# A change to a kernel

A Trainium2 kernel in Tile. Each change is traced through the code before it is run; then its result is given, and at the end why.

## The inputs

From the reference program:

~~~python
D_MODEL = 1024
BATCH = 1
SEQ = 512
DEPTH = 2
CTX_LEN = 256
GRID_W = 64
N_MIXERS = 3
EXPAND = 2
D_INNER = EXPAND * D_MODEL
EPS = 1e-6
DIFF_DH = 64
DIFF_VDH = 2 * DIFF_DH
DIFF_HEADS = D_INNER // DIFF_VDH
ATTN_QBLOCK = 128
ROPE_THETA = 10000.0
NA_DH = 64
NA_HEADS = D_INNER // NA_DH
NA_WIN_H = 8
NA_WIN_W = 16
NA_QCB = NA_WIN_W
NA_BAND = 2 * NA_WIN_W
NA_NCB = GRID_W // NA_QCB
MLSTM_HEADS = 4
MLSTM_DH = D_INNER // MLSTM_HEADS
MLSTM_CONV = 4
MLSTM_CONV_PAD = (2, 1)
QKV_BLOCK = 4
QKV_NBLK = D_INNER // QKV_BLOCK
MLSTM_CHUNK = 64
kernel_name = "hybrid_diffattn_natten_mlstm_prefix_dit"
F32 = jnp.float32
_drawn_inputs = setup_inputs
def setup_inputs(seed: int = 0) -> dict:
    key = jax.random.key(seed)
    ks = iter(jax.random.split(key, 48))
    def nrm(shape, s):
        return jax.random.normal(next(ks), shape, F32) * s
    D, E = D_MODEL, D_INNER
    n_a = len(range(0, DEPTH, N_MIXERS))
    n_b = len(range(1, DEPTH, N_MIXERS))
    n_c = len(range(2, DEPTH, N_MIXERS))
    f_bias = jnp.linspace(3.0, 6.0, MLSTM_HEADS, dtype=F32) + nrm((n_c, 2, MLSTM_HEADS), 0.1)
    i_bias = nrm((n_c, 2, MLSTM_HEADS), 0.1)
    return {
        "x": nrm((BATCH, SEQ, D), 1.0),
        "c": nrm((BATCH, D), 1.0),
        "ctx": nrm((BATCH, CTX_LEN, D), 1.0),
        "c_ctx": nrm((D,), 1.0),
        "mod_w": nrm((DEPTH, D, 3 * D), 0.5 * D ** -0.5),
        "mod_b": nrm((DEPTH, 3 * D), 0.02),
        "norm_g": 1.0 + nrm((DEPTH, D), 0.02),
        "a_w_in": nrm((n_a, D, 4 * E), D ** -0.5),
        "a_w_out": nrm((n_a, E, D), E ** -0.5),
        "a_qn_g": 1.0 + nrm((n_a, DIFF_DH), 0.02),
        "a_kn_g": 1.0 + nrm((n_a, DIFF_DH), 0.02),
        "a_lam": nrm((n_a, 4, DIFF_DH), 0.1),
        "a_subln_g": 1.0 + nrm((n_a, DIFF_VDH), 0.02),
        "b_w_in": nrm((n_b, D, 4 * E), D ** -0.5),
        "b_w_out": nrm((n_b, E, D), E ** -0.5),
        "b_qn_g": 1.0 + nrm((n_b, NA_DH), 0.02),
        "b_kn_g": 1.0 + nrm((n_b, NA_DH), 0.02),
        "b_rpb": nrm((n_b, NA_HEADS, 2 * NA_WIN_H - 1, 2 * NA_WIN_W - 1), 0.1),
        "c_w_in": nrm((n_c, D, 3 * E), D ** -0.5),
        "c_conv_w": nrm((n_c, MLSTM_CONV, E), MLSTM_CONV ** -0.5),
        "c_conv_b": nrm((n_c, E), 0.02),
        "c_wq": nrm((n_c, QKV_NBLK, QKV_BLOCK, QKV_BLOCK), QKV_BLOCK ** -0.5),
        "c_wk": nrm((n_c, QKV_NBLK, QKV_BLOCK, QKV_BLOCK), QKV_BLOCK ** -0.5),
        "c_wv": nrm((n_c, QKV_NBLK, QKV_BLOCK, QKV_BLOCK), QKV_BLOCK ** -0.5),
        "c_gate_w": nrm((n_c, 2, 3 * E, 2 * MLSTM_HEADS), (3 * E) ** -0.5),
        "c_gate_b": jnp.concatenate([i_bias, f_bias], axis=-1),
        "c_mhn_g": 1.0 + nrm((n_c, E), 0.02),
        "c_skip": 1.0 + nrm((n_c, E), 0.02),
        "c_w_out": nrm((n_c, E, D), E ** -0.5),
    }
def setup_inputs(seed=0):
    import zlib
    import numpy as np
    out = dict(_drawn_inputs(seed))
    spreads = {}
    factors = {'mod_b': 3.383,
     'norm_g': 8.0,
     'a_qn_g': 8.0,
     'a_kn_g': 8.0,
     'a_lam': 8.0,
     'a_subln_g': 8.0,
     'b_qn_g': 8.0,
     'b_kn_g': 8.0,
     'b_rpb': 8.0}
    for name, (base, spread) in spreads.items():
        noise = np.random.default_rng([zlib.crc32(name.encode()), seed]).standard_normal(out[name].shape)
        drawn = base * np.exp(spread * noise) if base else spread * noise
        out[name] = jnp.asarray(drawn.astype(out[name].dtype))
    for name, factor in factors.items():
        out[name] = (out[name] * factor).astype(out[name].dtype)
    return out
~~~

## The kernel

This version passes the check below. Parts that the changes do not touch are left out, as marked.

~~~python
import math
from contextlib import ExitStack
import concourse.bass as bass
import concourse.tile as tile
from concourse import mybir
from concourse.masks import make_identity
F32 = mybir.dt.float32
F32R = mybir.dt.float32r
AF = mybir.ActivationFunctionType
ALU = mybir.AluOpType
AX = mybir.AxisListType
PSUM = bass.MemoryType.PSUM
DRAM = bass.MemoryType.DRAM
P = 128
D = 1024
KT = 8
NG = 16
EPS = 1e-6
LAM_INIT = 0.8 - 0.6 * math.exp(-0.3 * 0)
BIG = 1e30
# ... lines 21 to 28 stand in the diff
    def tile(self, shape, dtype, name, tag):
        return self.pool.tile(shape, dtype, name=name, tag=tag, bufs=BUFS.get(tag, 2))
class K:
    def __init__(self, tc, A):
        self.tc, self.nc, self.A = tc, tc.nc, A
    def setup(self, es):
        tc, nc, A = self.tc, self.nc, self.A
        self.cst = es.enter_context(tc.tile_pool(name="cst", bufs=1))
        self.sb = Pool(es.enter_context(tc.tile_pool(name="sb", bufs=2)))
        self.dr = es.enter_context(tc.tile_pool(name="dr", bufs=1, space=DRAM))
        self.pj = es.enter_context(tc.tile_pool(name="pj", bufs=2, space=PSUM))
        self.pm = es.enter_context(tc.tile_pool(name="pm", bufs=3, space=PSUM))
# ... lines 41 to 47 stand in the diff
        nc.vector.memset(self.ones, 1.0)
        self.mhalf = c.tile([P, 16], F32, name="mhalf")
# ... lines 50 to 114 stand in the diff
                if j == 0:
                    nc.scalar.activation(u[:, j, :], u[:, j, :], AF.Identity, bias=b[:, k : k + 1], scale=a[:, k : k + 1])
                else:
                    nc.vector.tensor_scalar(u[:, j, :], u[:, j, :], a[:, k : k + 1], b[:, k : k + 1], ALU.mult, ALU.add)
            nc.scalar.copy(hi[:, k2, :], u)
            nc.vector.tensor_tensor(lo[:, k2, :], u, hi[:, k2, :], ALU.subtract)
        return hi, lo
    def split_w(self, src, shape):
        nc, sb = self.nc, self.sb
        raw = sb.tile(shape, F32, name="wraw", tag="wraw")
        nc.sync.dma_start(raw, src)
        hi = sb.tile(shape, F32R, name="whi", tag="whi")
        lo = sb.tile(shape, F32R, name="wlo", tag="wlo")
# ... lines 128 to 130 left out
    def load_w(self, name, g):
        return [self.split_w(self.A[name][g, q], [P, 2, 512]) for q in range(4)]
    def project(self, W, u, j, lo_c=0, hi_c=512):
        nc = self.nc
        ps = self.pj.tile([P, 512], F32, name="pj", tag="pj")
# ... lines 136 to 138 left out
        for kt in range(KT):
# ... lines 140 to 146 left out
        nc, sb = self.nc, self.sb
        nh = nq // 64
        sq = sb.tile([P, nq], F32, name="sqk", tag="sq")
        nc.scalar.activation(sq, ps[:, 256 - nq : 256], AF.Square)
        ss = sb.tile([P, nh], F32, name="ssk", tag="ss")
        nc.vector.tensor_reduce(ss, sq.rearrange("p (h d) -> p h d", d=64), AX.X, ALU.add)
        nc.gpsimd.tensor_scalar(ss, ss, 1.0 / 64, EPS, ALU.mult, ALU.add)
        rs = sb.tile([P, nh], F32, name="rsk", tag="rs")
# ... lines 155 to 166 left out
    def q_transposed(self, qds):
        nc = self.nc
        pq = self.pm.tile([P, 2, 256], F32, name="pq", tag="m")
        for h in range(2):
            for j in range(2):
                nc.tensor.transpose(pq[:, h, j * P : j * P + P], qds[j][:, h].rearrange("p a d -> p (a d)"), self.ident)
        qT = self.sb.tile([P, 2, 2, 256], F32R, name="qT", tag="qT")
        nc.scalar.copy(qT[:, 0], pq)
        nc.vector.tensor_tensor(qT[:, 1], pq, qT[:, 0], ALU.subtract)
        return qT
    def k_transposed(self, ks, KS, half):
        nc = self.nc
        pk = self.pm.tile([P, 256], F32, name="pk", tag="m")
        for j in range(2):
            nc.tensor.transpose(pk[:, j * P : j * P + P], ks[j], self.ident)
        s = slice(half * 256, half * 256 + 256)
        nc.scalar.copy(KS[0:64, 0, s], pk[0:64])
        nc.scalar.copy(KS[64:128, 1, s], pk[64:128])
        nc.vector.tensor_tensor(KS[64:128, 0, s], pk[0:64], KS[0:64, 0, s], ALU.subtract)
        nc.vector.tensor_tensor(KS[0:64, 1, s], pk[64:128], KS[64:128, 1, s], ALU.subtract)
    def gate_z(self, pz, dst, mul=None, scale=None):
        nc, sb = self.nc, self.sb
        th = sb.tile([P, P], F32, name="th", tag="th")
        nc.scalar.activation(th, pz, AF.Tanh, scale=0.5)
# ... lines 191 to 195 left out
    def rope(self, ps, t):
        nc, sb = self.nc, self.sb
        v = ps[:, 0:256].rearrange("p (s h d) -> p s h d", s=2, h=2)
        t1 = sb.tile([P, 256], F32, name="t1", tag="t1")
        t2 = sb.tile([P, 256], F32, name="t2", tag="t2")
# ... lines 201 to 203 left out
        for s in range(2):
            o, i = (a[:, s * P : s * P + P].rearrange("p (h t d) -> p h t d", h=2, t=2) for a in (t2, ps))
            w = self.rs_[:, t, s].rearrange("p (t d) -> p t d", t=2).unsqueeze(1).broadcast_to([P, 2, 2, 32])
            nc.vector.tensor_tensor(o, i[:, :, ::-1, :], w, ALU.mult)
        nc.gpsimd.tensor_tensor(t1, t1, t2, ALU.add)
# ... lines 209 to 216 stand in the diff
        gs = sb.tile([P, 2, 128], F32, name="gqs", tag="t2")
        nc.sync.dma_start(g, A["again"][0:1].broadcast_to([P, 2, 128]))
        nc.sync.dma_start(gs, A["again"][1:2].broadcast_to([P, 2, 128]))
# ... lines 220 to 229 stand in the diff
        nc.sync.dma_start(lv, A["lam"].unsqueeze(0).broadcast_to([P, 4, 64]))
        lt = sb.tile([P, 2, 64], F32, name="lt", tag="th")
        ls = c.tile([P, 2], F32, name="ls")
        nc.vector.tensor_tensor(lt, lv[:, 0:4:2], lv[:, 1:4:2], ALU.mult)
        nc.vector.tensor_reduce(ls, lt, AX.X, ALU.add)
        le = c.tile([P, 2], F32, name="le")
        nc.scalar.activation(le, ls, AF.Exp)
# ... lines 237 to 246 stand in the diff
            Z = sb.tile([P, 2, P], F32, name="Z", tag="Z")
            for j in range(2):
                ps = self.project(W, U[half], j)
                rs = self.qk_rstd(ps, 256)
                if half == 0:
                    t1 = sb.tile([P, 256], F32, name="t1", tag="t1")
                    nc.vector.tensor_tensor(t1, ps[:, 0:256], self.gctx, ALU.mult)
                else:
                    t1 = self.rope(ps, (half - 1) * 2 + j)
                nc.scalar.copy(V[:, 0, j], ps[:, 256:384])
                nc.vector.tensor_tensor(V[:, 1, j], ps[:, 256:384], V[:, 0, j], ALU.subtract)
                self.gate_z(ps[:, 384:512], Z[:, j], mul=self.subg)
                qd = sb.tile([P, 2, 2, 64], F32, name="qd", tag="qd")
                self.put_q(t1[:, 0:128], rs[:, 0:2], qd)
                k = sb.tile([P, P], F32, name="kk", tag="kk")
# ... lines 262 to 271 stand in the diff
        for half in range(3):
            nk = 256 if half == 0 else 768
            nt = nk // P
            qT = G["q"][half]
            wT = [sb.tile([P, 2, 2, 256], F32R, name="wTa", tag="wT") for _ in range(nt // 2)]
            l0sq = sb.tile([P, 2], F32, name="l0sq", tag="l0sq")
            for j in range(2):
# ... lines 279 to 285 stand in the diff
                                             start=(i == 0), stop=(i == 1))
                nm = sb.tile([P, 2], F32, name="nm", tag="nm")
                nc.vector.tensor_reduce(nm, S[:, :, 0:nk], AX.X, ALU.max, negate=True)
                p = sb.tile([P, 2, nk], F32, name="pexp", tag="x8")
                l = sb.tile([P, 2], F32, name="l", tag="l")
                for h in range(2):
                    nc.scalar.activation(p[:, h], S[:, h, 0:nk], AF.Exp, bias=nm[:, h : h + 1], accum_out=l[:, h : h + 1])
                r1 = sb.tile([P, 1], F32, name="r1", tag="r1")
                nc.vector.reciprocal(r1, l[:, 1:2])
                sc = sb.tile([P, 1], F32, name="sc", tag="sc")
# ... lines 296 to 301 stand in the diff
                    for i in range(nb):
                        nc.tensor.transpose(pw[:, i], p[:, 0, (b0 + i) * P : (b0 + i) * P + P], self.ident)
                    for i0 in range(0, nb, 2):
                        w = wT[(b0 + i0) // 2]
# ... lines 306 to 348 stand in the diff
            t = sb.tile([P, 2, 704], F32, name=f"pp{i}", tag="x8")
# ... lines 350 to 359 stand in the diff
            for j in range(2):
                if half == 0:
                    ps = self.project(W, U[half], j, 128, 384)
                    rs = self.qk_rstd(ps, 128)
                    t1 = sb.tile([P, 256], F32, name="t1", tag="t1")
                    nc.vector.tensor_tensor(t1[:, 128:256], ps[:, 128:256], self.gb[:, 128:256], ALU.mult)
                    rk = rs
                else:
                    ps = self.project(W, U[half], j)
                    rs = self.qk_rstd(ps, 256)
                    t1 = sb.tile([P, 256], F32, name="t1", tag="t1")
                    nc.vector.tensor_tensor(t1, ps[:, 0:256], self.gb, ALU.mult)
                    rk = rs[:, 2:4]
                    qd = sb.tile([P, 2, 2, 64], F32, name="qd", tag="qd")
                    self.put_q(t1[:, 0:128], rs[:, 0:2], qd)
                    qds.append(qd)
                    if j == 0:
                        Z = sb.tile([P, 2, P], F32, name="Zb", tag="Z")
                        G["z"].append(Z)
                    self.gate_z(ps[:, 384:512], Z[:, j])
                k = sb.tile([P, P], F32, name="kk", tag="kk")
                self.put_k(t1[:, 128:256], rk, k)
                ks.append(k)
                pv = ps[:, 256:384].rearrange("p (h d) -> p h d", d=64)
# ... lines 384 to 457 stand in the diff
        po = self.pm.tile([P, 4, P], F32, name="pob", tag="m")
        for n in range(4):
            nc.tensor.transpose(po[:, n], pair[:, n * P : n * P + P], self.ident)
        y = sb.tile([P, 4, P], F32, name="yb", tag="y")
        nc.vector.tensor_tensor(y.rearrange("p n (h d) -> p n h d", h=2), po.rearrange("p n (h d) -> p n h d", h=2),
                                rl.unsqueeze(3).broadcast_to([P, 4, 2, 64]), ALU.mult)
        for i in range(2):
            nc.gpsimd.tensor_tensor(y[:, 2 * i : 2 * i + 2], y[:, 2 * i : 2 * i + 2], G["z"][i], ALU.mult)
        py = self.pm.tile([P, 512], F32, name="pyb", tag="m")
        for n in range(4):
            nc.tensor.transpose(py[:, n * P : n * P + P], y[:, n], self.ident)
        yT = sb.tile([P, 512], F32, name="yTb", tag="yT")
# ... lines 470 to 556 stand in the diff
        "x", "c", "ctx", "c_ctx", "mod_w", "mod_b", "norm_g", "a_w_in", "a_w_out", "a_qn_g", "a_kn_g", "a_lam",
        "a_subln_g", "b_w_in", "b_w_out", "b_qn_g", "b_kn_g", "b_rpb")}
    x = a["x"][0].reshape(8, 64, 1024).transpose(1, 0, 2).reshape(512, 1024)
    tok = np.concatenate([a["ctx"][0], x], axis=0)
    xT = np.ascontiguousarray(tok.reshape(3, 256, 8, 128).transpose(0, 3, 2, 1))
# ... lines 562 to 574 left out
    row, col = (t % 8).astype(np.float32), (t // 8).astype(np.float32)
# ... lines 576 to 586 left out
    rpb = a["b_rpb"][0]
# ... lines 588 to 595 left out
    mask = np.zeros((128, 3, 32, 8), np.float32)
    for geo, (n, start) in enumerate(((0, 0), (1, 8), (3, 32))):
        q = n * 16 + qc
        ws = np.clip(q - 8, 0, 48)
        kc = start + np.arange(32)
        v = (kc[None] >= ws[:, None]) & (kc[None] < ws[:, None] + 16)
        mask[:, geo] = np.where(v, 0.0, BIG)[:, :, None]
    f = lambda z: np.ascontiguousarray(z.astype(np.float32))
# ... lines 604 to 610 stand in the diff
        "wb": w_in(a["b_w_in"][0]),
        "wo0": w_out(a["a_w_out"][0]),
        "wo1": w_out(a["b_w_out"][0]),
        "cos": f(cos), "sin": f(sin),
        "again": np.ascontiguousarray(again), "bgain": np.ascontiguousarray(bgain),
# ... lines 616 to 626 left out
    A = {n: nc.dram_tensor(n, a.shape, mybir.dt.from_np(a.dtype), kind="ExternalInput").ap() for n, a in arrays.items()}
# ... lines 628 to 634 left out
~~~

## The check

Each version is built for the chip and then run in the instruction-level simulator with its race detector on. The run must end, and the outputs must be finite and agree with the reference within bounds. A version can fail by a data race, a semaphore race, a deadlock, NaN or inf, wrong values, a read of memory that it has not written, or a refusal by the build. The simulator fills memory that was never written with NaN and refuses most reads of bytes that still belong to an earlier tile. Tile gives a tile its slot at its first write; tiles of one tag take their slots in the order in which the code first writes them, while other ready work may be reordered; a deadlock over slots is found when the kernel is built. The race detector takes semaphore waits and drains, with what follows from them, as order. Queue order serves between TensorE's matmuls and transposes, except in the row-tile case below; on another engine it does not order a compute instruction's write after an earlier compute instruction's read, whatever the distance. It also counts as data races, when nothing orders them, two engines on one PSUM bank and 32-partition quadrant, reads included; two matmuls from different row tiles of one tiling mode into one bank and quadrant; and two Pool instructions in which different Q7 cores both read or both write the same 16 partitions, the cores being counted from each operand's start partition. A wait on an engine's compute instruction covers its earlier compute instructions. Most reads of SBUF or PSUM bytes last written under another tensor's name are refused, padding included.

## Change 1, to the kernel above

~~~diff
--- before.py
+++ after.py
@@ -21,8 +21,8 @@
 LATS = (1, 2)
 def bc(ap, shape):
     return ap.broadcast_to(shape)
-BUFS = dict(x8=2, wraw=2, whi=5, wlo=5, u=6, wT=4, qT=4, K=2, V=4, Z=4, ss=4, rs=4, nm=4,
-            oT=1, y=1, yT=1, sq=1, th=1, t2=1, braw=1)
+BUFS = dict(x8=2, wraw=2, whi=5, wlo=5, u=6, wT=4, qT=4, K=2, V=6, Z=4, ss=4, rs=4, nm=4,
+            oT=1, y=1, yT=1, sq=1, th=1, t2=1, braw=1, tab=1, tab2=1)
 class Pool:
     def __init__(self, pool):
         self.pool = pool
@@ -41,7 +41,6 @@
         c = self.cst
         self.yd = [self.dr.tile([3, 4, P, 4, 256], F32, name=f"yd{i}") for i in range(2)]
         self.h1d = self.dr.tile([2, P, KT, 256], F32, name="h1d")
-        self.cv = {}
         self.ident = c.tile([P, P], F32, name="ident")
         make_identity(nc, self.ident)
         self.ones = c.tile([P, P], F32, name="ones")
@@ -50,65 +49,96 @@
         nc.vector.memset(self.mhalf, -0.5)
     def load_vecs(self):
         nc, A = self.nc, self.A
-        out = []
+        self.vecs = []
         for v in range(2):
-            t = self.sb.tile([P, D], F32, name=f"cv{v}", tag="x8")
+            t = self.sb.tile([P, D], F32, name=f"cv{v}", tag="bm")
             nc.sync.dma_start(t, A["cvec"][v : v + 1, :].broadcast_to([P, D]))
-            th = self.sb.tile([P, D], F32, name=f"cvt{v}", tag="wraw")
+            th = self.sb.tile([P, D], F32, name=f"cvt{v}", tag="wT")
             nc.scalar.activation(th, t, AF.Tanh, scale=0.5)
             nc.vector.scalar_tensor_tensor(th, th, 1.0, t, ALU.add, ALU.mult)
             nc.vector.tensor_scalar(t, th, 0.5, None, ALU.mult)
-            out.append(t)
-        return out
-    def mod_init(self, layer):
+            self.vecs.append(t)
+    def mod_init(self):
         nc, A, c = self.nc, self.A, self.cst
-        mb = c.tile([P, 24], F32, name=f"mb{layer}")
-        nc.sync.dma_start(mb, A["modb"][layer])
-        ng = c.tile([P, KT], F32, name=f"ng{layer}")
-        nc.sync.dma_start(ng, A["normg"][layer])
-        e = [c.tile([P, 24], F32, name=f"e{layer}_{v}") for v in range(2)]
-        return dict(mb=mb, ng=ng, e=e, layer=layer)
-    def mod_chunk(self, m, ch, vecs, which=(0, 1), pool=False):
+        self.e, self.mb, self.ng = [], [], []
+        for layer in range(2):
+            mb = c.tile([P, 24], F32, name=f"mb{layer}")
+            nc.sync.dma_start(mb, A["modb"][layer])
+            ng = c.tile([P, KT], F32, name=f"ng{layer}")
+            nc.sync.dma_start(ng, A["normg"][layer])
+            self.mb.append(mb)
+            self.ng.append(ng)
+            self.e.append(c.tile([P, 24, 2], F32, name=f"e{layer}"))
+    def mod_first(self):
+        nc, A, c, sb = self.nc, self.A, self.cst, self.sb
+        x = c.tile([P, KT, 2], F32, name="cT")
+        nc.sync.dma_start(x, A["cvecT"])
+        s = c.tile([P, KT, 2], F32, name="csT")
+        nc.scalar.activation(s, x, AF.Tanh, scale=0.5)
+        nc.vector.scalar_tensor_tensor(s, s, 1.0, x, ALU.add, ALU.mult)
+        nc.vector.tensor_scalar(s, s, 0.5, None, ALU.mult)
+        for cb in (2, 3, 0, 1):
+            ps = self.pj.tile([2, 512], F32, name="pmod", tag="pj")
+            for q in range(4):
+                w = sb.tile([P, 2, 512], F32, name="modw", tag=("qT", "wT")[q % 2])
+                nc.sync.dma_start(w, A["modw0"][cb, q])
+                for i in range(2):
+                    kt = 2 * q + i
+                    nc.tensor.matmul(ps, s[:, kt], w[:, i], start=(kt == 0), stop=(kt == KT - 1))
+            row = sb.tile([2, 512], F32, name="erow", tag="yT")
+            nc.vector.tensor_copy(row, ps)
+            pe = self.pm.tile([P, 4, 2], F32, name="pe", tag="m")
+            for i in range(4):
+                nc.tensor.transpose(pe[:, i], row[:, i * P : i * P + P], self.ident[0:2, 0:2])
+            nc.vector.tensor_copy(self.e[0][:, 4 * cb : 4 * cb + 4], pe)
+    def mod_chunk(self, layer, ch):
         nc, A = self.nc, self.A
         w = self.sb.tile([P, D], F32, name="modw", tag="wraw")
-        nc.sync.dma_start(w, A["modw"][m["layer"], ch])
-        for v in which:
+        nc.sync.dma_start(w, A["modw"][layer * 24 + ch - 16])
+        for v in range(1 if layer == 1 and ch >= 16 else 2):
             junk = self.sb.tile([P, D], F32, name="mjunk", tag="wT")
             nc.vector.tensor_tensor_reduce(
-                out=junk, in0=w, in1=vecs[v], op0=ALU.mult, op1=ALU.add,
-                scale=1.0, scalar=0.0, accum_out=m["e"][v][:, ch : ch + 1])
-    def mod_finish(self, m, v, part):
+                out=junk, in0=w, in1=self.vecs[v], op0=ALU.mult, op1=ALU.add,
+                scale=1.0, scalar=0.0, accum_out=self.e[layer][:, ch, v : v + 1])
+    def mod_finish(self, layer, v, part):
         nc, c = self.nc, self.cst
         s = slice(8 * part, 8 * part + 8)
-        r = c.tile([P, KT], F32, name=f"mod{m['layer']}_{v}_{part}")
-        nc.vector.tensor_tensor(r, m["e"][v][:, s], m["mb"][:, s], ALU.add)
+        r = c.tile([P, KT], F32, name=f"mod{layer}_{v}_{part}")
+        nc.vector.tensor_tensor(r, self.e[layer][:, s, v], self.mb[layer][:, s], ALU.add)
         if part == 1:
-            nc.vector.scalar_tensor_tensor(r, r, 1.0, m["ng"], ALU.add, ALU.mult)
+            nc.vector.scalar_tensor_tensor(r, r, 1.0, self.ng[layer], ALU.add, ALU.mult)
         return r
-    def make_u(self, x, a, b):
-        nc, sb = self.nc, self.sb
+    def norm_stats(self, x):
+        nc, sb = self.nc, self.sb
+        acc = sb.tile([P, 256], F32, name="nacc", tag="t1")
         ss = self.pm.tile([P, 256], F32, name="ss", tag="m")
+        part = sb.tile([P, 4, 256], F32, name="npart", tag="wT")
         for kp in range(4):
-            sq = sb.tile([P, 2, 256], F32, name="sq", tag="bm")
+            sq = sb.tile([P, 2, 256], F32, name="sq", tag="pb")
             nc.scalar.activation(sq, x[:, 2 * kp : 2 * kp + 2, :], AF.Square)
-            for j in range(2):
-                nc.tensor.matmul(ss, self.ones, sq[:, j, :], start=(kp == 0 and j == 0), stop=(kp == 3 and j == 1))
+            nc.vector.tensor_tensor(part[:, kp], sq[:, 0], sq[:, 1], ALU.add)
+        nc.vector.tensor_tensor(part[:, 0:2], part[:, 0:2], part[:, 2:4], ALU.add)
+        nc.vector.tensor_tensor(acc, part[:, 0], part[:, 1], ALU.add)
+        nc.tensor.matmul(ss, self.ones, acc, start=True, stop=True)
         v = sb.tile([P, 256], F32, name="nv", tag="t1")
         nc.vector.tensor_scalar(v, ss, 1.0 / D, EPS, ALU.mult, ALU.add)
-        r = sb.tile([P, 256], F32, name="nr", tag="qd")
+        r = sb.tile([P, 256], F32, name="nr", tag="sq")
         nc.vector.reciprocal(r, v)
-        s = sb.tile([P, 256], F32, name="ns", tag="sq")
+        s = sb.tile([P, 256], F32, name="ns", tag="qd")
         nc.scalar.activation(s, r, AF.Sqrt)
         t = sb.tile([P, 256], F32, name="nt", tag="t2")
         nc.vector.tensor_tensor(t, s, s, ALU.mult)
         nc.vector.tensor_tensor(t, t, v, ALU.mult)
         nc.vector.tensor_scalar(t, t, -0.5, 1.5, ALU.mult, ALU.add)
         nc.vector.tensor_tensor(s, s, t, ALU.mult)
+        return s
+    def make_u(self, x, s, a, b):
+        nc, sb = self.nc, self.sb
         hi = sb.tile([P, KT, 256], F32R, name="uhi", tag="u")
         lo = sb.tile([P, KT, 256], F32R, name="ulo", tag="u")
         for kp in range(4):
             k2 = slice(2 * kp, 2 * kp + 2)
-            u = sb.tile([P, 2, 256], F32, name="uf", tag="bm")
+            u = sb.tile([P, 2, 256], F32, name="uf", tag="pb")
             nc.vector.tensor_tensor(u, x[:, k2, :], s.unsqueeze(1).broadcast_to([P, 2, 256]), ALU.mult)
             for j in range(2):
                 k = 2 * kp + j
@@ -209,8 +239,8 @@
         return t1
     def a_tables(self):
         nc, A, c, sb = self.nc, self.A, self.cst, self.sb
-        self.rc = c.tile([P, 4, 2, 64], F32, name="rc")
-        self.rs_ = c.tile([P, 4, 2, 64], F32, name="rs_")
+        tab = sb.tile([P, 2, 4, 2, 64], F32, name="tab", tag="tab")
+        self.rc, self.rs_ = tab[:, 0], tab[:, 1]
         nc.sync.dma_start(self.rc, A["cos"])
         nc.sync.dma_start(self.rs_, A["sin"])
         g = sb.tile([P, 2, 128], F32, name="gq", tag="t1")
@@ -220,10 +250,10 @@
         for t in range(4):
             nc.vector.tensor_tensor(self.rc[:, t], self.rc[:, t], g[:, :, 0:64], ALU.mult)
             nc.vector.tensor_tensor(self.rs_[:, t], self.rs_[:, t], gs[:, :, 0:64], ALU.mult)
-        self.gctx = c.tile([P, 256], F32, name="gctx")
+        tab2 = sb.tile([P, 384], F32, name="tab2", tag="tab2")
+        self.gctx, self.subg = tab2[:, 0:256], tab2[:, 256:384]
         nc.vector.tensor_scalar(self.gctx[:, 0:128], g[:, 0], 0.125, None, ALU.mult)
         nc.vector.tensor_copy(self.gctx[:, 128:256], g[:, 1])
-        self.subg = c.tile([P, P], F32, name="subg")
         nc.sync.dma_start(self.subg, A["subg"].broadcast_to([P, P]))
         nc.vector.tensor_scalar(self.subg, self.subg, 0.5 * (1.0 - LAM_INIT), None, ALU.mult)
         lv = sb.tile([P, 4, 64], F32, name="lv", tag="sq")
@@ -237,10 +267,10 @@
         self.nlam = c.tile([P, 1], F32, name="nlam")
         nc.vector.tensor_tensor(self.nlam, le[:, 1:2], le[:, 0:1], ALU.subtract)
         nc.vector.tensor_scalar(self.nlam, self.nlam, -LAM_INIT, None, ALU.add)
-    def a_project(self, g, U, W):
+    def a_project(self, G, U, W):
         nc, sb = self.nc, self.sb
         KS = sb.tile([P, 2, 768], F32R, name="KS", tag="K")
-        G = dict(KS=KS, q={}, v={}, z={})
+        G.update(KS=KS, q={}, v={}, z={})
         for half in range(3):
             qds, ks = [], []
             V = sb.tile([P, 2, 2, P], F32R, name="V", tag="V")
@@ -262,10 +292,11 @@
                 self.put_k(t1[:, 128:256], rs[:, 2:4], k)
                 qds.append(qd)
                 ks.append(k)
-            G["q"][half] = self.q_transposed(qds)
-            self.k_transposed(ks, KS, half)
-            G["v"][half], G["z"][half] = V, Z
-        return G
+                if j == 1:
+                    G["q"][half] = self.q_transposed(qds)
+                    self.k_transposed(ks, KS, half)
+                    G["v"][half], G["z"][half] = V, Z
+                yield
     def a_attend(self, g, G):
         nc, sb = self.nc, self.sb
         KS = G["KS"]
@@ -279,7 +310,6 @@
                 S = self.psS.tile([P, 2, 768], F32, name="S", tag="S")
                 for h in range(2):
                     pieces = [(0, 256)] if half == 0 else [(0, 512), (512, 768)] if h == 0 else [(0, 256), (256, 768)]
-                    base = 0 if half == 0 else 0
                     for a, b in pieces:
                         for i in range(2):
                             nc.tensor.matmul(S[:, h, a:b], qT[:, i, h, j * P : j * P + P], KS[:, h, a:b],
@@ -296,6 +326,8 @@
                 nc.vector.scalar_tensor_tensor(sc, l[:, 0:1], self.nlam, r1, ALU.mult, ALU.mult)
                 nc.vector.tensor_tensor(l0sq[:, j : j + 1], l[:, 0:1], l[:, 0:1], ALU.mult)
                 nc.vector.scalar_tensor_tensor(p[:, 0], p[:, 1], sc, p[:, 0], ALU.mult, ALU.add)
+                self.flush()
+                yield
                 for b0 in range(0, nt, 4):
                     nb = min(4, nt - b0)
                     pw = self.pm.tile([P, 4, P], F32, name="pw", tag="m")
@@ -306,43 +338,51 @@
                         qs = slice(j * P, j * P + P)
                         nc.scalar.copy(w[:, 0, :, qs], pw[:, i0 : i0 + 2])
                         nc.vector.tensor_tensor(w[:, 1, :, qs], pw[:, i0 : i0 + 2], w[:, 0, :, qs], ALU.subtract)
-            o = self.pm.tile([P, 256], F32, name="oT", tag="m")
-            for kt in range(nt):
-                V, w = G["v"][kt // 2], wT[kt // 2]
-                i = kt % 2
-                nc.tensor.matmul(o, V[:, 0, i], w[:, 0, i], start=(kt == 0), stop=False)
-                nc.tensor.matmul(o, V[:, 0, i], w[:, 1, i], start=False, stop=False)
-                nc.tensor.matmul(o, V[:, 1, i], w[:, 0, i], start=False, stop=(kt == nt - 1))
-            oT = sb.tile([P, 256], F32, name="oTs", tag="oT")
-            nc.scalar.copy(oT, o)
-            po = self.pm.tile([P, 2, P], F32, name="po", tag="m")
-            for j in range(2):
-                nc.tensor.transpose(po[:, j], oT[:, j * P : j * P + P], self.ident)
-            ms = sb.tile([P, 2], F32, name="ms", tag="ms")
-            for j in range(2):
-                jk = sb.tile([P, P], F32, name="jk", tag="th")
-                nc.scalar.activation(jk, po[:, j], AF.Square, accum_out=ms[:, j : j + 1])
-            nc.gpsimd.tensor_scalar(ms, ms, 1.0 / P, None, ALU.mult)
-            nc.gpsimd.tensor_scalar(l0sq, l0sq, EPS, None, ALU.mult)
-            nc.gpsimd.tensor_tensor(ms, ms, l0sq, ALU.add)
-            nc.gpsimd.tensor_tensor(ms, ms, self.mhalf[:, 0:2], ALU.pow)
-            y = sb.tile([P, 2, P], F32, name="y", tag="y")
-            for j in range(2):
-                nc.vector.scalar_tensor_tensor(y[:, j], po[:, j], ms[:, j : j + 1], G["z"][half][:, j], ALU.mult, ALU.mult)
-            py = self.pm.tile([P, 256], F32, name="py", tag="m")
-            for j in range(2):
-                nc.tensor.transpose(py[:, j * P : j * P + P], y[:, j], self.ident)
-            yT = sb.tile([P, 256], F32, name="yT", tag="yT")
-            nc.scalar.copy(yT, py)
-            nc.sync.dma_start(self.yd[0][half, g // 4, :, g % 4, :], yT)
+                if j == 1:
+                    o = self.pm.tile([P, 256], F32, name="oT", tag="m")
+                    for kt in range(nt):
+                        V, w = G["v"][kt // 2], wT[kt // 2]
+                        i = kt % 2
+                        nc.tensor.matmul(o, V[:, 0, i], w[:, 0, i], start=(kt == 0), stop=False)
+                        nc.tensor.matmul(o, V[:, 0, i], w[:, 1, i], start=False, stop=False)
+                        nc.tensor.matmul(o, V[:, 1, i], w[:, 0, i], start=False, stop=(kt == nt - 1))
+                    oT = sb.tile([P, 256], F32, name="oTs", tag="oT")
+                    nc.scalar.copy(oT, o)
+                    self.pending = lambda a=(g, G, half, oT, l0sq): self.a_post(*a)
+    def flush(self):
+        if self.pending:
+            self.pending()
+            self.pending = None
+    def a_post(self, g, G, half, oT, l0sq):
+        nc, sb = self.nc, self.sb
+        po = self.pm.tile([P, 2, P], F32, name="po", tag="m")
+        for j in range(2):
+            nc.tensor.transpose(po[:, j], oT[:, j * P : j * P + P], self.ident)
+        ms = sb.tile([P, 2], F32, name="ms", tag="ms")
+        for j in range(2):
+            jk = sb.tile([P, P], F32, name="jk", tag="th")
+            nc.scalar.activation(jk, po[:, j], AF.Square, accum_out=ms[:, j : j + 1])
+        nc.gpsimd.tensor_scalar(ms, ms, 1.0 / P, None, ALU.mult)
+        nc.gpsimd.tensor_scalar(l0sq, l0sq, EPS, None, ALU.mult)
+        nc.gpsimd.tensor_tensor(ms, ms, l0sq, ALU.add)
+        nc.gpsimd.tensor_tensor(ms, ms, self.mhalf[:, 0:2], ALU.pow)
+        y = sb.tile([P, 2, P], F32, name="y", tag="y")
+        for j in range(2):
+            nc.vector.scalar_tensor_tensor(y[:, j], po[:, j], ms[:, j : j + 1], G["z"][half][:, j], ALU.mult, ALU.mult)
+        py = self.pm.tile([P, 256], F32, name="py", tag="m")
+        for j in range(2):
+            nc.tensor.transpose(py[:, j * P : j * P + P], y[:, j], self.ident)
+        yT = sb.tile([P, 256], F32, name="yT", tag="yT")
+        nc.scalar.copy(yT, py)
+        nc.sync.dma_start(self.yd[0][half, g // 4, :, g % 4, :], yT)
     def b_tables(self):
         nc, A, c, sb = self.nc, self.A, self.cst, self.sb
         g = sb.tile([P, 2, 128], F32, name="gqb", tag="t1")
         nc.sync.dma_start(g, A["bgain"].broadcast_to([P, 2, 128]))
-        self.gb = c.tile([P, 256], F32, name="gb")
+        self.gb = sb.tile([P, 256], F32, name="gb", tag="tab2")
         nc.vector.tensor_scalar(self.gb[:, 0:128], g[:, 0], -0.125, None, ALU.mult)
         nc.vector.tensor_copy(self.gb[:, 128:256], g[:, 1])
-        self.mask = c.tile([P, 3, 256], F32, name="mask")
+        self.mask = sb.tile([P, 3, 256], F32, name="mask", tag="tab")
         nc.sync.dma_start(self.mask, A["mask"])
         self.pp = []
         for i in range(2):
@@ -350,10 +390,10 @@
             nc.gpsimd.memset(t[:, :, 0:64], 0.0)
             nc.gpsimd.memset(t[:, :, 320:384], 0.0)
             self.pp += [t[:, 0], t[:, 1]]
-    def b_project(self, g, U, W):
+    def b_project(self, G, U, W):
         nc, sb = self.nc, self.sb
         KS = sb.tile([P, 2, 768], F32R, name="KSb", tag="K")
-        G = dict(KS=KS, q={}, v={}, z=[])
+        G.update(KS=KS, q={}, v={}, z=[])
         for half in range(3):
             qds, ks = [], []
             V = sb.tile([P, 2, 2, 2, 64], F32R, name="Vb", tag="V")
@@ -384,74 +424,98 @@
                 for h in range(2):
                     nc.scalar.copy(V[:, j, h, h], pv[:, h])
                     nc.vector.tensor_tensor(V[:, j, h, 1 - h], pv[:, h], V[:, j, h, h], ALU.subtract)
-            if half:
-                G["q"][half] = self.q_transposed(qds)
-            self.k_transposed(ks, KS, half)
-            G["v"][half] = V
-        return G
-    def b_attend(self, g, G):
+                if j == 1:
+                    if half:
+                        G["q"][half] = self.q_transposed(qds)
+                    self.k_transposed(ks, KS, half)
+                    G["v"][half] = V
+                if half or j:
+                    yield
+    def b_scores(self, g, G, h, l):
         nc, sb, A = self.nc, self.sb, self.A
         KS = G["KS"]
+        raw = sb.tile([P, 384], F32, name="braw", tag="braw")
+        nc.sync.dma_start(raw, A["rpb"][2 * g + h])
+        bm = sb.tile([P, 4, 256], F32, name="bm", tag="bm")
+        for geo in range(3):
+            o = 128 - 64 * geo
+            nc.gpsimd.tensor_tensor(bm[:, geo], self.mask[:, geo], raw[:, o : o + 256], ALU.subtract)
+        nc.gpsimd.memset(bm[:, 3], 0.0)
+        pn = []
+        for n in range(4):
+            geo = (0, 1, 1, 2)[n]
+            k0 = 256 + (0, 64, 192, 256)[n]
+            S = self.psS.tile([P, 512], F32, name="Sb", tag="S")
+            qT = G["q"][1 + n // 2]
+            for c, k in ((0, k0), (256, 0)):
+                for i in range(2):
+                    nc.tensor.matmul(S[:, c : c + 256], qT[:, i, h, (n % 2) * P : (n % 2) * P + P],
+                                     KS[:, h, k : k + 256], start=(i == 0), stop=(i == 1))
+            S2 = S.rearrange("p (a b) -> p a b", a=2)
+            nm = sb.tile([P, 1], F32, name="nmb", tag="nm")
+            nc.vector.tensor_tensor_reduce(out=S2, in0=S2, in1=bm[:, geo : 4 : 3 - geo], op0=ALU.add, op1=ALU.min,
+                                           scale=1.0, scalar=BIG, accum_out=nm)
+            if n in (1, 2):
+                p = self.pp[2 * h + n - 1]
+                dst = p[:, 64:704].rearrange("p (a b) -> p a b", b=320)[:, :, 0:256]
+            else:
+                p = sb.tile([P, 512], F32, name="pb", tag="pb")
+                dst = p.rearrange("p (a b) -> p a b", a=2)
+            nc.scalar.activation(dst, S2, AF.Exp, bias=nm, scale=-1.0, accum_out=l[:, n, h : h + 1])
+            pn.append(p)
+        return pn
+    def b_weights(self, pn, kts, wts):
+        nc, sb = self.nc, self.sb
+        for kt in kts:
+            ns = {0: (0, 1), 1: (0, 1, 2), 2: (1, 2, 3), 3: (2, 3)}.get(kt, (0, 1, 2, 3))
+            pw = self.pm.tile([P, 512], F32, name="pwb", tag="m")
+            for n in ns:
+                if kt >= 4:
+                    o = (384 if n in (1, 2) else 256) + (kt - 4) * P
+                else:
+                    o = (kt - (0, 0, 1, 2)[n]) * P
+                nc.tensor.transpose(pw[:, n * P : n * P + P], pn[n][:, o : o + P], self.ident)
+            w = sb.tile([P, 2, 512], F32R, name="wTb", tag="wT")
+            c = slice(ns[0] * P, ns[-1] * P + P)
+            nc.scalar.copy(w[:, 0, c], pw[:, c])
+            nc.vector.tensor_tensor(w[:, 1, c], pw[:, c], w[:, 0, c], ALU.subtract)
+            wts.append((kt, w, c))
+    def b_values(self, G, h, o, wts, first, last):
+        for kt, w, c in wts:
+            half = 0 if kt >= 4 else 1 + kt // 2
+            V = G["v"][half][:, kt % 2, h].rearrange("p a d -> p (a d)")
+            for s in range(2):
+                self.nc.tensor.matmul(o[:, c], V, w[:, s, c], start=(kt == first and s == 0), stop=(kt == last and s == 1))
+    def b_attend(self, g, G):
+        nc, sb = self.nc, self.sb
         l = sb.tile([P, 4, 2], F32, name="lb", tag="lb")
         pair = sb.tile([P, 512], F32, name="pair", tag="oT")
-        for h in range(2):
-            raw = sb.tile([P, 384], F32, name="braw", tag="braw")
-            nc.sync.dma_start(raw, A["rpb"][2 * g + h])
-            bm = sb.tile([P, 4, 256], F32, name="bm", tag="bm")
-            for geo in range(3):
-                o = 128 - 64 * geo
-                nc.gpsimd.tensor_tensor(bm[:, geo], self.mask[:, geo], raw[:, o : o + 256], ALU.subtract)
-            nc.gpsimd.memset(bm[:, 3], 0.0)
-            pn = []
-            for n in range(4):
-                geo = (0, 1, 1, 2)[n]
-                k0 = 256 + (0, 64, 192, 256)[n]
-                S = self.psS.tile([P, 512], F32, name="Sb", tag="S")
-                qT = G["q"][1 + n // 2]
-                for i in range(2):
-                    lh = qT[:, i, h, (n % 2) * P : (n % 2) * P + P]
-                    nc.tensor.matmul(S[:, 0:256], lh, KS[:, h, k0 : k0 + 256], start=(i == 0), stop=(i == 1))
-                for i in range(2):
-                    lh = qT[:, i, h, (n % 2) * P : (n % 2) * P + P]
-                    nc.tensor.matmul(S[:, 256:512], lh, KS[:, h, 0:256], start=(i == 0), stop=(i == 1))
-                S2 = S.rearrange("p (a b) -> p a b", a=2)
-                nm = sb.tile([P, 1], F32, name="nmb", tag="nm")
-                nc.vector.tensor_tensor_reduce(out=S2, in0=S2, in1=bm[:, geo : 4 : 3 - geo], op0=ALU.add, op1=ALU.min,
-                                               scale=1.0, scalar=BIG, accum_out=nm)
-                if n in (1, 2):
-                    p = self.pp[2 * h + n - 1]
-                    dst = p[:, 64:704].rearrange("p (a b) -> p a b", b=320)[:, :, 0:256]
-                else:
-                    p = sb.tile([P, 512], F32, name="pb", tag="pb")
-                    dst = p.rearrange("p (a b) -> p a b", a=2)
-                nc.scalar.activation(dst, S2, AF.Exp, bias=nm, scale=-1.0, accum_out=l[:, n, h : h + 1])
-                pn.append(p)
-            wts = {}
-            for kt in (4, 5, 0, 1, 2, 3):
-                ns = {0: (0, 1), 1: (0, 1, 2), 2: (1, 2, 3), 3: (2, 3)}.get(kt, (0, 1, 2, 3))
-                pw = self.pm.tile([P, 512], F32, name="pwb", tag="m")
-                for n in ns:
-                    if kt >= 4:
-                        o = (384 if n in (1, 2) else 256) + (kt - 4) * P
-                    else:
-                        o = (kt - (0, 0, 1, 2)[n]) * P
-                    nc.tensor.transpose(pw[:, n * P : n * P + P], pn[n][:, o : o + P], self.ident)
-                w = sb.tile([P, 2, 512], F32R, name="wTb", tag="wT")
-                c = slice(ns[0] * P, ns[-1] * P + P)
-                nc.scalar.copy(w[:, 0, c], pw[:, c])
-                nc.vector.tensor_tensor(w[:, 1, c], pw[:, c], w[:, 0, c], ALU.subtract)
-                wts[kt] = (w, c)
-            o = self.pm.tile([P, 512], F32, name="oTb", tag="m")
-            for i, kt in enumerate((4, 5, 0, 1, 2, 3)):
-                w, c = wts[kt]
-                half = 0 if kt >= 4 else 1 + kt // 2
-                V = G["v"][half][:, kt % 2, h].rearrange("p a d -> p (a d)")
-                for s in range(2):
-                    nc.tensor.matmul(o[:, c], V, w[:, s, c], start=(i == 0 and s == 0), stop=(i == 5 and s == 1))
+        def fold(h, o):
             tmp = sb.tile([P, 512], F32, name="otmp", tag="pb")
             a, b = slice(h * 64, h * 64 + 64), slice(64 - h * 64, 128 - h * 64)
             nc.scalar.copy(tmp[a], o[b])
             nc.vector.tensor_tensor(pair[a], o[a], tmp[a], ALU.add)
+        pn = self.b_scores(g, G, 0, l)
+        self.flush()
+        yield
+        for h in range(2):
+            w = []
+            self.b_weights(pn, (4, 5, 0), w)
+            if h == 0:
+                pn1 = self.b_scores(g, G, 1, l)
+            yield
+            o = self.pm.tile([P, 512], F32, name="oTb", tag="m")
+            self.b_values(G, h, o, w, 4, 3)
+            w = []
+            self.b_weights(pn, (1, 2, 3), w)
+            self.b_values(G, h, o, w, 4, 3)
+            fold(h, o)
+            if h == 0:
+                pn = pn1
+            yield
+        self.pending = lambda: self.b_post(g, G, l, pair)
+    def b_post(self, g, G, l, pair):
+        nc, sb = self.nc, self.sb
         rl = sb.tile([P, 4, 2], F32, name="rl", tag="rl")
         nc.vector.reciprocal(rl, l)
         nc.vector.tensor_scalar(rl, rl, 0.5, None, ALU.mult)
@@ -470,87 +534,139 @@
         nc.scalar.copy(yT, py)
         for i in range(2):
             nc.sync.dma_start(self.yd[1][1 + i, g // 4, :, g % 4, :], yT[:, i * 256 : i * 256 + 256])
-    def out_proj(self, layer, half, gate, sink):
+    def out_proj(self, layer, half, gate, tags, G):
         nc, sb, A = self.nc, self.sb, self.A
-        ys = []
-        for q in range(4):
-            raw = sb.tile([P, 4, 256], F32, name="yraw", tag="wraw")
+        parts = [[], []]
+        for i, (tag, n) in enumerate(tags):
+            for q in range(16 // n):
+                parts[i].append(sb.tile([P, n, 256], F32R, name="yhl", tag=tag))
+        def part(i, kt, k=1):
+            n = 16 // len(parts[i])
+            return parts[i][kt // n][:, kt % n : kt % n + k]
+        def load_y(q):
+            raw = sb.tile([P, 4, 256], F32, name="yraw", tag="K")
             nc.sync.dma_start(raw, self.yd[layer][half, q])
-            hi = sb.tile([P, 4, 256], F32R, name="yhi", tag="qT")
-            lo = sb.tile([P, 4, 256], F32R, name="ylo", tag="wT")
+            hi = part(0, 4 * q, 4)
             nc.scalar.copy(hi, raw)
-            nc.vector.tensor_tensor(lo, raw, hi, ALU.subtract)
-            ys.append((hi, lo))
+            nc.vector.tensor_tensor(part(1, 4 * q, 4), raw, hi, ALU.subtract)
         x = sb.tile([P, KT, 256], F32, name="xres", tag="x8")
-        nc.sync.dma_start(x, A["xT"][half] if layer == 0 else self.h1d[half - 1])
-        for d in range(KT):
+        G["x"] = x
+        def start(d):
             W = [self.split_w(A["wo%d" % layer][d, q], [P, 8, P]) for q in range(2)]
-            ps = self.pj.tile([P, 256], F32, name="pjo", tag="pj")
-            for kt in range(16):
+            return W, self.pj.tile([P, 256], F32, name="pjo", tag="pj")
+        def products(W, ps, kts):
+            for kt in kts:
                 wh, wl = W[kt // 8]
-                yh, yl = ys[kt // 4]
                 a, b = wh[:, kt % 8], wl[:, kt % 8]
-                c, e = yh[:, kt % 4], yl[:, kt % 4]
+                c, e = part(0, kt)[:, 0], part(1, kt)[:, 0]
                 nc.tensor.matmul(ps, a, c, start=(kt == 0), stop=False)
                 nc.tensor.matmul(ps, a, e, start=False, stop=False)
                 nc.tensor.matmul(ps, b, c, start=False, stop=(kt == 15))
+        for q in range(3):
+            load_y(q)
+        early = [start(d) for d in range(2)]
+        for W, ps in early:
+            products(W, ps, range(12))
+        yield
+        load_y(3)
+        nc.sync.dma_start(x, A["xT"][half] if layer == 0 else self.h1d[half - 1])
+        for d in range(KT):
+            W, ps = early[d] if d < 2 else start(d)
+            products(W, ps, range(12 if d < 2 else 0, 16))
             nc.vector.scalar_tensor_tensor(x[:, d], ps, gate[:, d : d + 1], x[:, d], ALU.mult, ALU.add)
-        sink(x)
-        return x
+            if layer == 1:
+                nc.sync.dma_start(A["out"][half - 1, :, d], x[:, d])
+            elif half:
+                nc.sync.dma_start(self.h1d[half - 1, :, d], x[:, d])
+            yield
     def run(self):
         tc, nc, A = self.tc, self.nc, self.A
+        self.pending = None
+        def steps(gen, n):
+            for _ in range(n):
+                next(gen, None)
+        def weave(a, b, counts):
+            for n in counts:
+                steps(a, 1)
+                steps(b, n)
+            for gen in (a, b):
+                for _ in gen:
+                    pass
         with ExitStack() as es:
             self.setup(es)
             sb = self.sb
-            m = [self.mod_init(i) for i in range(2)]
-            vecs = self.load_vecs()
-            for ch in range(24):
-                self.mod_chunk(m[0], ch, vecs)
-            for ch in range(24):
-                self.mod_chunk(m[1], ch, vecs, (0, 1) if ch < 16 else (0,))
-            mods = {}
-            for l in range(2):
-                for v in range(2):
-                    for part in range(3):
-                        if l == 1 and v == 1 and part == 2:
-                            continue
-                        mods[l, v, part] = self.mod_finish(m[l], v, part)
+            self.mod_init()
+            xs = {}
+            def load_x(half):
+                xs[half] = sb.tile([P, KT, 256], F32, name="xin", tag="x8")
+                nc.sync.dma_start(xs[half], A["xT"][half])
+            load_x(0)
+            rs = self.norm_stats(xs[0])
+            self.mod_first()
             self.a_tables()
+            W = self.load_w("wa", 0)
+            am = [[self.mod_finish(0, v, part) for part in range(2)] for v in range(2)]
+            U = [self.make_u(xs[0], rs, am[1][1], am[1][0])]
+            G = {}
+            proj = self.a_project(G, U, W)
+            for half in LATS:
+                load_x(half)
+                U.append(self.make_u(xs[half], self.norm_stats(xs[half]), am[0][1], am[0][0]))
+                steps(proj, 2)
+            steps(proj, 9)
+            self.load_vecs()
+            chunks = [(0, c) for c in range(16, 24)] + [(1, c) for c in range(24)]
+            with tc.tile_pool(name="psA", bufs=1, space=PSUM) as psS:
+                self.psS = psS
+                for g in range(NG):
+                    att = self.a_attend(g, G)
+                    if g + 1 < NG:
+                        W = self.load_w("wa", g + 1)
+                        G = {}
+                        for c in chunks[2 * g + 2 * (g == 0) : 2 * g + 2 * (g == 0) + 2]:
+                            self.mod_chunk(*c)
+                        if g == 0:
+                            for c in chunks[:2]:
+                                self.mod_chunk(*c)
+                        weave(att, self.a_project(G, U, W), (1,) * 6)
+                    else:
+                        for c in chunks[2 * g : 2 * g + 2]:
+                            self.mod_chunk(*c)
+                        gate = [self.mod_finish(0, v, 2) for v in range(2)]
+                        bm = [[self.mod_finish(1, v, part) for part in range(3 - v)] for v in range(2)]
+                        R = {}
+                        weave(att, self.out_proj(0, 0, gate[1], (("u", 8), ("u", 8)), R), (0, 1, 0, 2, 3, 3))
+                self.flush()
             U = []
             for half in range(3):
-                v = 1 if half == 0 else 0
-                x = sb.tile([P, KT, 256], F32, name="xin", tag="x8")
-                nc.sync.dma_start(x, A["xT"][half])
-                U.append(self.make_u(x, mods[0, v, 1], mods[0, v, 0]))
-            with tc.tile_pool(name="psA", bufs=1, space=PSUM) as psS:
-                self.psS = psS
-                W = self.load_w("wa", 0)
-                G = self.a_project(0, U, W)
-                for g in range(NG):
-                    if g + 1 < NG:
-                        W = self.load_w("wa", g + 1)
-                    self.a_attend(g, G)
-                    if g + 1 < NG:
-                        G = self.a_project(g + 1, U, W)
-            U = []
-            for half in range(3):
-                v = 1 if half == 0 else 0
-                x = self.out_proj(0, half, mods[0, v, 2],
-                                  lambda t: None if half == 0 else nc.sync.dma_start(self.h1d[half - 1], t))
-                U.append(self.make_u(x, mods[1, v, 1], mods[1, v, 0]))
+                if half:
+                    R = {}
+                    for _ in self.out_proj(0, half, gate[0], ((("qT", 4), ("wT", 4)) if half == 1 else (("u", 8), ("qT", 4))), R):
+                        pass
+                m = bm[1] if half == 0 else bm[0]
+                U.append(self.make_u(R["x"], self.norm_stats(R["x"]), m[1], m[0]))
+            W = self.load_w("wb", 0)
             self.b_tables()
+            G = {}
+            for _ in self.b_project(G, U, W):
+                pass
             with tc.tile_pool(name="psB", bufs=3, space=PSUM) as psS:
                 self.psS = psS
-                W = self.load_w("wb", 0)
-                G = self.b_project(0, U, W)
                 for g in range(NG):
+                    att = self.b_attend(g, G)
                     if g + 1 < NG:
                         W = self.load_w("wb", g + 1)
-                    self.b_attend(g, G)
-                    if g + 1 < NG:
-                        G = self.b_project(g + 1, U, W)
-            for half in LATS:
-                self.out_proj(1, half, mods[1, 0, 2], lambda t: nc.sync.dma_start(A["out"][half - 1], t))
+                        G = {}
+                        weave(att, self.b_project(G, U, W), (1, 1, 1, 1, 1))
+                    else:
+                        last = self.out_proj(1, 1, bm[0][2], (("u", 8), ("u", 8)), {})
+                        steps(att, 4)
+                        steps(last, 1)
+                        steps(att, 2)
+                self.flush()
+                steps(last, 9)
+            for _ in self.out_proj(1, 2, bm[0][2], (("u", 8), ("qT", 4)), {}):
+                pass
 def _host(inp):
     import numpy as np
     a = {k: np.asarray(inp[k]) for k in (
@@ -604,7 +720,9 @@
     return {
         "xT": xT,
         "cvec": np.ascontiguousarray(np.concatenate([a["c"], a["c_ctx"][None]], axis=0)),
-        "modw": np.ascontiguousarray(a["mod_w"].transpose(0, 2, 1).reshape(2, 24, 128, 1024)),
+        "cvecT": np.ascontiguousarray(np.stack([a["c"][0], a["c_ctx"]], axis=1).reshape(8, 128, 2).transpose(1, 0, 2)),
+        "modw0": np.ascontiguousarray(a["mod_w"][0, :, :2048].reshape(4, 2, 128, 4, 512).transpose(3, 0, 2, 1, 4)),
+        "modw": np.ascontiguousarray(a["mod_w"].transpose(0, 2, 1).reshape(48, 128, 1024)[16:]),
         "modb": np.ascontiguousarray(a["mod_b"].reshape(2, 24, 128).transpose(0, 2, 1)),
         "normg": np.ascontiguousarray(a["norm_g"].reshape(2, 8, 128).transpose(0, 2, 1)),
         "wa": w_in(a["a_w_in"][0], rot),
~~~

### Trace

1. The diff in order.
- BUFS: V goes from 4 to 6; tab=1 and tab2=1 are new.
- `self.cv` goes.
- The vectors move to tags bm and wT.
- `mod_init`, `mod_first`, `mod_chunk` and `mod_finish` use `e[layer]` of shape [P,24,2]. `mod_first` is a TensorE path through pj and m, with tags qT, wT and yT.
- `norm_stats` is split off, with tags t1, wT, pb, sq, qd and t2.
- Tables go into tab and tab2.
- Projections and attentions become generators; `a_post` and `b_post` are deferred through `self.pending`.
- `b_scores`, `b_weights` and `b_values` are split out.
- `out_proj` takes tag lists and loads y through K.
- `run` weaves.
- The host adds cvecT and modw0, and modw is cut to 32 rows.

2. SBUF space. Removed constants: rc and rs_ 4096, gctx 1024, subg 512, gb 1024, mask 3072, in all 9728 B. Added: V 2x2048, tab 4096, tab2 1536, in all 9728 B. cT and csT add 128 B. e stays at 384 B and the mod results stay at eleven.
Tags in bytes: x8 16384, wraw 8192, whi and wlo 40960, u 49152, wT 16384, qT 16384, K 12288, V 12288, Z 4096, oT/y/yT 6144, sq/th/t2/t1 4608, braw 1536, bm 8192, pb 4096, qd and kk 3072, tabs 5632. That is 209408. Constants are about 2304 and small tags about 832, giving 212544. The SBUF page of the Trainium skill leaves about 208 KiB, 212992 B. It is tight: tiles in left-out lines are not counted, so space remains a small risk.

3. `mod_first`. modw0 reshapes to (4,2,128,4,512) and transposes to [cb,q,p,i,col], so row (2q+i)*128+p matches kt=2q+i. cvecT is [p,kt,v]. `ps` is [2,512], one bank, fp32. start is only at kt=0 and stop at kt=7. `row` [2,128] is transposed with ident[0:2,0:2] into pe[:, i], [P,2]. cb=2 fills chunks 8..11 and cb=1 fills 4..7, so all 16 chunks exist before `am`. One row tile serves the four transposes. Operands are legal: PSUM is read by VectorE, and the matmuls read SBUF.

4. Are all chunks covered? The list has 32. g=0 takes [2:4] and then [:2]; g=1 takes [2:4] again; g=2 takes [4:6]; g=15 takes [30:32]. The repeat writes equal values. Index layer*24+ch-16 runs 0..31. Layer 1 with v=1 and ch>=16 is skipped, and `range(3 - v)` never reads it. The vectors stay in the two bm slots, which no other phase A tile takes.

5. `norm_stats`. The squares of eight k-tiles reduce to acc, and one ones-matmul sums partitions: the same sum. acc and v fill the two t1 slots. s sits in qd until `make_u`. Steps of `proj` come only after `make_u`, and each pair of steps ends with `q_transposed`, so qd never needs a third live tile. x8: xs[2] needs xs[0], whose last reader, U[0], is earlier. The generator reads U[half] only when stepped: half 0 at U length 2, half 1 at length 3, half 2 at length 3.

6. Phase A weave, g=0. Attend step 1 is scores h0j0; project step 1 writes V and Z number 4. Step 3 ends half 0, then scores half 1, then flushes, so Z half 0 is read before project step 3 writes Z number 5. qT: project step 2 takes slot 4; step 4 needs q[0], whose scores ended in attend step 2; step 6 needs q[1], ended in attend step 4. V: 3+3=6. K: 2. wT: three live, and the next half's first writes follow the value matmuls. l0sq: the pending one plus the new one is two. oT is written only after the previous flush. At g+1, step 1 flushes half 2 before any new Z. The lambda binds g, G, half, so rebinding G is harmless.

7. g=15, counts (0,1,0,2,3,3). `out_proj` step 1 reads y groups 0..11, all posted. Its u tiles are four, and every U reader is earlier. K: one slot holds KS, so the raws pass through the other. Allocation is from free slots and raw0 ends with its two converters, so raw1 proceeds. early holds two pj banks and four whi; attention uses neither. Step 2 follows attend step 4, and half 0 of g=15 was posted in step 3, so `load_y(3)` reads written data. x takes one x8 slot; each attend step transposes the old p before writing a new one, so one slot suffices. Yields are 1+8=9 and counts sum to 9.

8. Later `out_proj` calls. Half 1: qT 4 and wT 4 exactly fill those tags. Half 2: u has U0 and U1 (4) plus 2 = 6, and qT 4. `make_u` of half 2 then reuses the released two. part(1,4,4) with n=8 gives tile 0, 4:8. `make_u` on half 0 uses bm[1], on the others bm[0].

9. Phase B. `b_project` yields five times, `b_attend` five. z: 2+2 with the pending pair flushed in step 1, which is before the next project. qT 2+2, V 3+3, lb 2. `b_values` starts at kt=4, which covers all 512 columns, and stops at kt=3. Its `o` has its own bank, so transposes in between do not clear its bits. wT: w4, w5, w0, then one free slot; w2 and w3 wait on matmuls already ahead.

10. Does pb deadlock? Its count is the default, 2. Head 0 holds n=0 and n=3. `pn1 = self.b_scores(g, G, 1, l)` wants two more before head 0's kt 1..3 are transposed. Head 1 n=0 waits on the kt=1 transposes. These need o(h0), a pw bank and a wT slot, none written by head 1 scores; no m tile stands behind them. So they go first, as ready work. kt=3 frees n=3. S has three banks for the n=0, 1/2 and 3 pieces, n=1,2 going to pp; head 1 uses the second pp tile.
Then `tmp` of fold(0) wants a pb slot while head 1 holds both. Release of head 1 n=0 comes at its kt=1. By then m holds o(h0), o(h1) and one pw: three banks, enough. w4, w5, w0, w1 are four wT slots, enough. The project's pq and pk are released by their own copies. So `tmp` gets its slot, fold(0) frees o(h0), and the chain has no cycle, though it depends on reordering past blocked writes.

11. The end. `steps(att, 4)`, `steps(last, 1)`, `steps(att, 2)` reach the pending post; flush writes groups 15; `load_y(3)` follows. x waits for the first pp tile, whose last transposes are in att step 3. `steps(last, 9)` covers eight yields and the end. `out_proj(1,2)`: u 2, qT 4.

12. Tables: mask takes tab and gb takes tab2 after the last rope and gctx readers; each is fully written before use. pp's unwritten 640:704 is not read, since offsets end at 640.

13. Weighing. No fault was followed to an end. The riskiest new access is the first write of head 1's pb tiles over a full tag, closed by kt=1 and kt=3 in `self.b_weights(pn, (1, 2, 3), w)`, which need nothing of head 1. The remaining doubts are a build-time slot deadlock there and the thin SBUF margin. The forecast is a pass.

Verdict before the run: it passes the check (chance of passing: 75 in 100).

### Result

The version passed the check.

## Why change 1 passed

A near version produced NaN or inf:

~~~text
NonfiniteError: yd1_70 has 32768 nan elements, 25%
~~~

From that version to this one:

~~~diff
--- before.py
+++ after.py
@@ -551,12 +551,10 @@
             nc.vector.tensor_tensor(part(1, 4 * q, 4), raw, hi, ALU.subtract)
         x = sb.tile([P, KT, 256], F32, name="xres", tag="x8")
-        for d in range(KT):
+        G["x"] = x
+        def start(d):
             W = [self.split_w(A["wo%d" % layer][d, q], [P, 8, P]) for q in range(2)]
-            if d == 0:
-                for q in range(4):
-                    load_y(q)
-                nc.sync.dma_start(x, A["xT"][half] if layer == 0 else self.h1d[half - 1])
-            ps = self.pj.tile([P, 256], F32, name="pjo", tag="pj")
-            for kt in range(16):
+            return W, self.pj.tile([P, 256], F32, name="pjo", tag="pj")
+        def products(W, ps, kts):
+            for kt in kts:
                 wh, wl = W[kt // 8]
                 a, b = wh[:, kt % 8], wl[:, kt % 8]
@@ -565,4 +563,15 @@
                 nc.tensor.matmul(ps, a, e, start=False, stop=False)
                 nc.tensor.matmul(ps, b, c, start=False, stop=(kt == 15))
+        for q in range(3):
+            load_y(q)
+        early = [start(d) for d in range(2)]
+        for W, ps in early:
+            products(W, ps, range(12))
+        yield
+        load_y(3)
+        nc.sync.dma_start(x, A["xT"][half] if layer == 0 else self.h1d[half - 1])
+        for d in range(KT):
+            W, ps = early[d] if d < 2 else start(d)
+            products(W, ps, range(12 if d < 2 else 0, 16))
             nc.vector.scalar_tensor_tensor(x[:, d], ps, gate[:, d : d + 1], x[:, d], ALU.mult, ALU.add)
             if layer == 1:
@@ -570,5 +579,4 @@
             elif half:
                 nc.sync.dma_start(self.h1d[half - 1, :, d], x[:, d])
-            G["x"] = x
             yield
     def run(self):
@@ -628,5 +636,5 @@
                         bm = [[self.mod_finish(1, v, part) for part in range(3 - v)] for v in range(2)]
                         R = {}
-                        weave(att, self.out_proj(0, 0, gate[1], (("u", 8), ("u", 8)), R), (0, 0, 1, 2, 2, 2))
+                        weave(att, self.out_proj(0, 0, gate[1], (("u", 8), ("u", 8)), R), (0, 1, 0, 2, 3, 3))
                 self.flush()
             U = []
@@ -652,6 +660,10 @@
                         weave(att, self.b_project(G, U, W), (1, 1, 1, 1, 1))
                     else:
-                        weave(att, self.out_proj(1, 1, bm[0][2], (("u", 8), ("u", 8)), {}), (0, 0, 1, 1, 0))
+                        last = self.out_proj(1, 1, bm[0][2], (("u", 8), ("u", 8)), {})
+                        steps(att, 4)
+                        steps(last, 1)
+                        steps(att, 2)
                 self.flush()
+                steps(last, 9)
             for _ in self.out_proj(1, 2, bm[0][2], (("u", 8), ("qT", 4)), {}):
                 pass
~~~

The easiest place to break is group 15 of the second layer. Its result reaches `self.yd[1]` only in `b_post`, which `b_attend` merely stores in `self.pending` as its last act.

`load_y(q)` reads four groups per q, so `load_y(3)` needs group 15 written first. Here the first step of `last` calls `load_y` for q 0 to 2 and yields. `steps(att, 2)` then finishes the attention, `self.flush()` issues the post, and only `steps(last, 9)` reaches `load_y(3)`.

The near version called all four loads at `d == 0`. Its weave `(0, 0, 1, 1, 0)` ran that after the third attention step, before `pending` existed. Tile can order a read only after writes already issued, so this read found unwritten DRAM.

The message fits. One `self.yd[layer][half, q]` slice is 128 x 4 x 256 = 131072 elements, and 32768 NaN are 25%, one group of the four; group 15 is the likely one.

The deciding rule comes from the code's issue order and the stated NaN fill. In layer 0 the near weave `(0, 0, 1, 2, 2, 2)` was safe, because the third attention step flushes half 0's post first.

On a chip. No chip run of this version is shown, and a pass in the simulator leaves that open.

The trace in hindsight. The forecast was right. Step 11 decided it: "flush writes groups 15; `load_y(3)` follows" is the order whose absence gave NaN in the near version; step 7 did the same for layer 0. The final weighing ranked the pb slots as riskiest and did not name this read. The result settles the two open doubts, the SBUF margin of step 2 and the pb slot cycle of step 10, for the build. Step 2 rested partly on left-out lines, and step 10 on reordering past blocked writes.

To carry over. When a producer's final store is deferred into a pending callback and its consumer is woven in as a generator, step both by hand for the last group and check that the flush is issued before the load that includes that group.
